# A change to a kernel

A Trainium2 kernel in raw Bass. Each change is traced through the code before it is run; then its result is given, and at the end why.

## The inputs

From the reference program:

~~~python
D_MODEL = 1024
BATCH = 1
SEQ = 512
DEPTH = 1
GRID_W = 64
CTX_LEN = 256
D_MIX = D_MODEL
ML_HEADS = 4
ML_HEAD_DIM = 128
ML_WIDTH = ML_HEADS * ML_HEAD_DIM
HG_HEADS = 4
HG_HEAD_DIM = 128
HG_WIDTH = HG_HEADS * HG_HEAD_DIM
ML_COLS = 4 * ML_WIDTH + 4 * ML_HEADS
HG_COLS = 5 * HG_WIDTH
IN_COLS = ML_COLS + HG_COLS
CONV_W = 3
D_FF = 2816
ML_CHUNK = 64
HG_CHUNK = 32
N_MOD = 6
EPS = 1e-6
F32 = jnp.float32
DEPTH_2 = 2
SB_HEADS = 4
SB_HEAD_DIM = 64
Q_BLOCK = 128
RET_HEADS = 4
RET_QK_DIM = 64
RET_V_DIM = 128
RET_CHUNK = 128
ROPE_BASE = 10000.0
POOL_GROUPS = 4
POOL_GROUP_DIM = 64
POOL_WINDOWS = (2, 4, 8, 16)
N_BRANCHES = 3
SB_W = SB_HEADS * SB_HEAD_DIM
RET_QK_W = RET_HEADS * RET_QK_DIM
RET_V_W = RET_HEADS * RET_V_DIM
POOL_W = POOL_GROUPS * POOL_GROUP_DIM
SPLITS = (SB_W, SB_W, SB_W, RET_QK_W, RET_QK_W, RET_V_W, RET_V_W, POOL_W, N_BRANCHES * D_MODEL)
D_IN = SB_W * 3 + RET_QK_W * 2 + RET_V_W * 2 + POOL_W + N_BRANCHES * D_MODEL
def setup_inputs(seed=0):
    out = dict(first_inputs(seed))
    for name, value in second_inputs(seed + 1).items():
        if name != "x":
            out[name + "_2"] = value
    return out
def setup_inputs(seed=0):
    import zlib
    import numpy as np
    out = dict(_drawn_inputs(seed))
    spreads = {}
    factors = {'mlstm_norm_w': 3.033,
     'hgrn_lb_logits': 8.0,
     'g_ffn1_2': 4.332,
     'pool_scale_2': 23.045,
     'g_ffn2_2': 38.364,
     'g_final_2': 22.72,
     'g_mix_2': 4.499}
    for name, (base, spread) in spreads.items():
        noise = np.random.default_rng([zlib.crc32(name.encode()), seed]).standard_normal(out[name].shape)
        drawn = base * np.exp(spread * noise) if base else spread * noise
        out[name] = __import__('jax').numpy.asarray(drawn.astype(out[name].dtype))
    for name, factor in factors.items():
        out[name] = (out[name] * factor).astype(out[name].dtype)
    return out
~~~

## The kernel

This version passes the check below. Parts that the changes do not touch are left out, as marked.

~~~python
from contextlib import ExitStack
import concourse.bass as bass
import numpy as np
from concourse import mybir
F32 = mybir.dt.float32
F32R = mybir.dt.float32r
U8 = mybir.dt.uint8
ALU = mybir.AluOpType
ACT = mybir.ActivationFunctionType
P = 128
D = 1024
KD = D // P
T = 512
# ... lines 14 to 17 left out
SLAB = 256
SB_HEADS, SB_DIM = 4, 64
RET_HEADS, RET_DIM = 4, 64
TT = T // P
# ... lines 22 to 29 left out
CT = 256
CTT = CT // P
TA = T + CT
TAT = TA // P
GRID = (T // 64, 64)
ML_HEADS, HG_HEADS = 4, 4
HEAD_DIM = 128
HEAD_SCALE = HEAD_DIM ** -0.5
ML_W = ML_HEADS * HEAD_DIM
# ... lines 39 to 59 left out
IN1_P, IN1_USE, IN1_CTX = [], [], []
uses_, ctx_uses_ = [0, 1], [0, 0]
for i_, (name_, _) in enumerate(IN1):
# ... lines 63 to 72 left out
    if i_ == 9:
        ML_USE = uses_[0]
# ... lines 75 to 87 left out
LATC = (slice(CT, TA), slice(0, T))
# ... lines 89 to 93 left out
def build(nc, io):
    with ExitStack() as ctx:
        base = [(nc.sbuf_base + 63) // 64 * 64]
        def place(name, shape, dt, at=None):
            size = int(np.prod(shape[1:])) * (1 if dt == U8 else 4)
            if at is None:
                at = base[0]
                base[0] = (at + size + 63) // 64 * 64
            return nc.alloc_sbuf_tensor_at(name, shape, dt, offset=at)
        def sem(name):
            return ctx.enter_context(nc.semaphore(name))
# ... lines 105 to 113 left out
        TILE = 4 * T
        uh = place("uh", [P, KF, T], F32R)
        ul = place("ul", [P, KF, T], F32R)
        scratch = base[0]
# ... lines 118 to 123 left out
        ident = place("ident", [P, P], F32)
        ones = place("ones", [P, P], F32)
        eps = place("eps", [P, 1], F32)
        col = place("col", [P, N_COL], F32)
        pad_at = (base[0] + 63) // 64 * 64
# ... lines 129 to 136 left out
        lb = place("lb", [P, 2, 4], F32)
# ... lines 138 to 143 stand in the diff
        cl = tile_at("cl", [P, KD, CT], 4, F32R)
        cx = tile_at("cx", [P, KD, CT], 8)
        modrow = [tile_at("modrow0", [2, 2 * D], 14), place("modrow1", [2, (N_MOD - 2) * D], F32, raw_at + 4 * 4 * 8 * SLAB)]
        cstd = tile_at("cstd", [P, CT], 12)
# ... lines 148 to 167 stand in the diff
        ym_l = tile_at("ym_l", [P, 4, T], 40, F32R)
        hq = tile_at("hq", [P, HG_HEADS, T], 8)
        hv = tile_at("hv", [P, TAT, ML_W], 12)
        hz = [tile_at(f"hz{d}", [P, HG_HEADS, TA], 18 + 6 * d) for d in range(2)]
        hg = tile_at("hg", [P, HG_HEADS, T], 0)
# ... lines 173 to 234 left out
        pm = [ctx.enter_context(nc.psum_tensor(f"pm{b}", [P, 2, T], F32)) for b in range(2)]
        pa = [ctx.enter_context(nc.psum_tensor(f"pa{b}", [P, T], F32)) for b in range(4)]
        raw_loaded = [sem("raw_loaded0"), sem("raw_loaded1")]
        hi_done, split_done, slab_used = sem("hi_done"), sem("split_done"), sem("slab_used")
        tick, vtick, stick, atick = sem("pool_tick"), sem("dve_tick"), sem("sync_tick"), sem("act_tick")
        pm_free = [sem("pm_free0"), sem("pm_free1")]
# ... lines 241 to 243 left out
        const_loaded, const_made = sem("const_loaded"), sem("const_made")
        x_loaded, ctx_loaded = sem("x_loaded"), sem("ctx_loaded")
        mod_row, mod_turned = sem("mod_row"), sem("mod_turned")
        mod_loaded, mod_used, mod_in, mod_done, lb_step, lb_exp = (
            [sem(f"mod_loaded{b}") for b in range(6)], sem("mod_used"), sem("mod_in"), sem("mod_done"), sem("lb_step"), sem("lb_exp"))
# ... lines 249 to 259 stand in the diff
        hdb, heab, hkq, ht_ready, ht_copied, hkv_ready, hs_done = (
            sem("hdb"), sem("heab"), sem("hkq"), sem("ht_ready"), sem("ht_copied"), sem("hkv_ready"), sem("hs_done"))
        hd_ready, hd_copied, hy_done, hx_exp, hx_up, hx_lo, ha_ready, ha_copied, ho_ready = (
            sem("hd_ready"), sem("hd_copied"), sem("hy_done"), sem("hx_exp"), sem("hx_up"), sem("hx_lo"), sem("ha_ready"), sem("ha_copied"),
# ... lines 264 to 282 left out
        def cols(name, at, n=1):
            return col[:, COL_AT[name] + at:COL_AT[name] + at + n]
        def mod_col(part, k, ctx_=0):
            return modc[:, KD * part + k, ctx_:ctx_ + 1]
        def live(d, j):
            return slice(P * j, T) if d == 0 else slice(0, P * j + P)
# ... lines 289 to 300 left out
        def mod_columns(bank, n):
            return bank[:, 0:2 * n].rearrange("p (t j) -> p t j", j=2)
        def chunk_blocks(ap, half):
# ... lines 304 to 311 stand in the diff
            return BASE_SLAB + l * (2 * FFN_SLABS + MIX_SLABS) + f * (FFN_SLABS + MIX_SLABS)
# ... lines 313 to 326 left out
        def _(sp):
# ... lines 328 to 346 left out
            for i, (name, c0) in enumerate(IN1):
# ... lines 348 to 351 left out
                if name == "gate":
                    src = io["w_in"][0].rearrange("(h k p) n -> h p k n", p=P, h=2)[i - 6][:, :, c0:c0 + P]
                    dst = raw[i % 2][:].rearrange("p k n -> p (k n)")[:, 0:KD // 2 * P].rearrange("p (k n) -> p k n", n=P)
# ... lines 355 to 432 left out
        @block.gpsimd
# ... lines 434 to 439 stand in the diff
            pool.sem_inc(slab_used, 2)
            def split(idx, b, loaded, n=8 * SLAB):
                pool.wait_ge(raw_loaded[b], 16 * loaded)
                pool.wait_ge(slab_used, idx - 1)
# ... lines 444 to 456 left out
            def mix(l):
# ... lines 458 to 465 left out
                    split(s0 + 13 + 4 * j, 1, n1 + 4 + 4 * j)
# ... lines 467 to 491 stand in the diff
                if n:
# ... lines 493 to 590 left out
        def _(act):
# ... lines 592 to 596 left out
            def norm_h(n, nh, src=x, W=T, hi=hh, shift=None, squares=True):
# ... lines 598 to 601 left out
                for k in range(KD):
                    act.wait_ge(hn_done, 8 * n + k + 1)
                    if shift is None:
# ... lines 605 to 615 stand in the diff
                act_root(act, 0, CT, cstd)
# ... lines 617 to 630 left out
                for i in range(4):
                    p = IN1_P[i]
                    act.wait_ge(slab_used, 2 + i + 1)
                    for t in range(2):
# ... lines 635 to 640 left out
                        if i >= 2:
                            if t == 1:
                                act.wait_ge(cpad_filled, 4 + i - 1)
                            nc.scalar.activation(cpad[t][:, 1:CT + 1], pa[p][:, CT * t:CT * t + CT], ACT.Copy).then_inc(
                                ctx_free[p] if t else cpad_filled, 1)
                    for t in range(2):
# ... lines 647 to 660 stand in the diff
                for g in range(4):
                    d = g // 2
                    dst = (GI, GF)[g % 2][d]
# ... lines 664 to 668 left out
                act.wait_ge(gsel_copied, 8)
                for d in range(2):
                    nc.scalar.activation(GT[d][:], GF[d][:], ACT.Abs).then_inc(gact, 1)
                    act.wait_ge(gact, 3 * d + 1)
# ... lines 673 to 728 stand in the diff
                    nc.scalar.activation(hf[d][:], hf[d][:], ACT.Ln).then_inc(hg_ln, 1)
                for i in range(10, IN1_SLABS):
                    name, e, p = IN1[i][0], i % 2, IN1_P[i]
                    if i == IN1_SLABS - 4:
# ... lines 733 to 739 stand in the diff
                            log_forget(1)
                        nc.scalar.activation(dst[:, 2 * e:2 * e + 2, :], pm[p][:], ACT.Silu).then_inc(pm_free[p], 1)
# ... lines 742 to 767 left out
                for lev in range(LEVELS * HG_N):
# ... lines 769 to 785 left out
# ... lines 786 to 798 stand in the diff
                norm_h(2, 2, shift=lambda k: mod_col(3, k))
                def take_centre(q, b, j):
                    act.wait_ge(slab_used, UP1_AT + 1 + b + 2 * j)
# ... lines 802 to 845 left out
            def mix(l):
# ... lines 847 to 900 left out
                def gate(g, j):
# ... lines 902 to 952 left out
        def dve_down(v, n, s1, add, low=None):
# ... lines 954 to 974 left out
        def dve_norm(v, n, nh, gain, out=None, src=x, W=T, hi=hh, lo=hl, shift=None):
# ... lines 976 to 979 left out
            def scaled(k):
                dst = hn[k % 2][:, 0:W] if out is None else out[:, k, :]
                if out is None and 8 * nh + k >= 2:
                    v.wait_ge(hl_done, 8 * nh + k - 1)
                nc.vector.scalar_tensor_tensor(dst, src[:, k, :], gain(k), (rstd if n else crstd)[:, 0:W], ALU.mult, ALU.mult).then_inc(hn_done, 1)
# ... lines 985 to 999 left out
        def _(v):
# ... lines 1001 to 1019 left out
            def conv_tile(c0, dst, w, taps):
                for n, (tap, view) in enumerate(taps):
                    if n:
                        v.wait_ge(conv_step, c0 + n)
                    if n == 0:
                        nc.vector.tensor_scalar(dst, view, w(tap), 1.0, ALU.mult, ALU.mult).then_inc(conv_step, 1)
                    else:
# ... lines 1027 to 1041 stand in the diff
                    v.wait_ge(pad_filled, i // 2 + 1)
                    if t:
                        v.wait_ge(pm_free[IN1_P[i // 2]], IN1_USE[i // 2] + 1)
# ... lines 1045 to 1054 left out
                for d in range(2):
# ... lines 1056 to 1063 left out
                    nc.vector.tensor_tensor(GI[d][:], GI[d][:], GT[d][:], ALU.subtract).then_inc(gstep, 1)
                    v.wait_ge(gstep, b + 3)
                    nc.vector.tensor_tensor_scan(GF[d][:, way], GI[d][:, way], GI[d][:, way], 0.0, ALU.max, ALU.max).then_inc(gstep, 1)
                    v.wait_ge(gstep, b + 4)
# ... lines 1068 to 1085 stand in the diff
                        pre(s + 1)
# ... lines 1087 to 1126 stand in the diff
            def hgrn():
                last_ctx = max(i for i, c in enumerate(IN1) if c[0] == "hv")
# ... lines 1129 to 1163 left out
                v.wait_ge(slab_used, 2 + IN1_SLABS)
                v.wait_ge(hep_done, 1)
                v.wait_ge(hgmask_loaded, 16)
                def output(h):
# ... lines 1168 to 1174 stand in the diff
# ... lines 1175 to 1333 left out
            def mix(l):
# ... lines 1335 to 1378 left out
                W = PAD + T
# ... lines 1380 to 1472 left out
            return nc.tensor.matmul(out, wl, ah, start=False, stop=stop)
# ... lines 1474 to 1480 stand in the diff
                pe.wait_ge(sq_added, 8 * n + KD)
                nc.tensor.matmul(pa[0][:, 0:W], ones[:], (std if n else cstd)[:, 0:W], start=True, stop=True).then_inc(sq_summed, 1)
# ... lines 1483 to 1591 left out
            def mod_turn(row, bank, n):
# ... lines 1593 to 1601 stand in the diff
                for g in range(4):
                    if g:
                        pe.wait_ge(gsel_copied, 2 * g - 1)
                    nc.tensor.matmul(pa[2][0:4, :], ident[0:16, 4 * g:4 * g + 4], gall[:, 0:T], start=True, stop=True).then_inc(gsel_ready, 1)
# ... lines 1606 to 1611 left out
                for d in range(2):
                    pe.wait_ge(gstep, 6 * d + 3)
                    for t in range(TAT):
                        at = LATC[d].start + P * t if t < TT else CTXC[d].start + P * (t - TT)
# ... lines 1616 to 1623 stand in the diff
                pe.wait_ge(pm_free[1], IN1_USE[5] + 1)
                def scores(s):
                    h, i = s // TAT, s % TAT
                    if s >= 2:
# ... lines 1628 to 1667 stand in the diff
                    pe.wait_ge(ctx_free[p], ctx_uses_[p])
# ... lines 1669 to 1678 left out
                def output(h):
                    n = 2 * h + 1
                    pe.wait_ge(hs_done, 5 * n + 5)
                    pe.wait_ge(ha_copied, LEVELS * (n + 1))
# ... lines 1683 to 1689 stand in the diff
                        nc.tensor.matmul(o, hv[:, c, P * h:P * h + P], ah[h % 2][:, cs], start=True, stop=False)
# ... lines 1691 to 1694 left out
                for lev in range(LEVELS * HG_N):
# ... lines 1696 to 1719 left out
                    if m == 4:
                        pe.wait_ge(ht_copied, 2 * n + 2)
                        for u, c in enumerate(HG_ORDER[d]):
                            o = pm[0][:, 1, P * u:P * u + P] if u < 4 else pa[3][:, P:2 * P]
                            last = nc.tensor.matmul(o, ktok[:, u, :], hv[:, c, P * h:P * h + P], start=True, stop=True)
                        last.then_inc(hkv_ready, 1)
# ... lines 1726 to 1738 stand in the diff
                pe.wait_ge(mod_in, 1)
# ... lines 1740 to 1746 left out
                for i in range(11, IN1_SLABS):
# ... lines 1748 to 1754 stand in the diff
                    pe.wait_ge(pm_free[b], OUT1_USE + i // 2)
# ... lines 1756 to 1923 left out
def constants():
# ... lines 1925 to 1942 left out
    lg = np.log(1.0 - 2.0 ** (-5.0 - np.arange(RET_HEADS, dtype=np.float64)))
    diff = (np.arange(T)[None, :] - np.arange(P)[:, None]).astype(np.float64)
# ... lines 1945 to 1951 stand in the diff
        for m in range(LEVELS):
            level = (s >> (m + 1) == t >> (m + 1)) & (s >> m & 1 == 0) & (t >> m & 1 == 1)
            queries = np.arange(P) >> m & 1 == 1 - d
# ... lines 1955 to 1960 left out
def packed(g):
    gate = np.zeros((4, P), np.float32)
# ... lines 1963 to 1984 left out
~~~

## The check

Each version is built for the chip and then run in the instruction-level simulator with its race detector on. The run must end, and the outputs must be finite and agree with the reference within bounds. A version can fail by a data race, a semaphore race, a deadlock, NaN or inf, wrong values, a read of memory that it has not written, or a refusal by the build. The simulator fills memory that was never written with NaN and refuses most reads of bytes that still belong to an earlier tile. The race detector takes semaphore waits and drains, with what follows from them, as order. Queue order serves between TensorE's matmuls and transposes, except in the row-tile case below; on another engine it does not order a compute instruction's write after an earlier compute instruction's read, whatever the distance. It also counts as data races, when nothing orders them, two engines on one PSUM bank and 32-partition quadrant, reads included; two matmuls from different row tiles of one tiling mode into one bank and quadrant; and two Pool instructions in which different Q7 cores both read or both write the same 16 partitions, the cores being counted from each operand's start partition. A wait on an engine's compute instruction covers its earlier compute instructions. Most reads of SBUF or PSUM bytes last written under another tensor's name are refused, padding included.

## Change 1, to the kernel above

~~~diff
--- before.py
+++ after.py
@@ -138,6 +138,9 @@
         om = place("om", [P, 2, 4], F32)
         oms = place("oms", [P, 2, 4], F32)
         gcol = place("gcol", [P, 2, TAT, ML_HEADS], F32)
+        VW = HEAD_DIM + 1
+        nought = place("nought", [1, 2 * VW], mybir.dt.bfloat16)
+        emt = place("emt", [P, 2, TT, ML_HEADS], F32)
         def tile_at(name, shape, n, dt=F32):
             return place(name, shape, dt, int(arena + n * TILE))
         ch = tile_at("ch", [P, KD, CT], 0, F32R)
@@ -148,20 +151,24 @@
         crstd = tile_at("crstd", [P, CT], 12.5)
         mq = tile_at("mq", [P, ML_HEADS, T], 8)
         mk = tile_at("mk", [P, ML_HEADS, TA], 12)
-        mv = tile_at("mv", [P, TAT, ML_W], 18)
-        mo = tile_at("mo", [P, ML_HEADS, T], 24)
-        GI = [tile_at(f"gi{d}", [4, TA], 28 + 1.5 * d) for d in range(2)]
-        GF = [tile_at(f"gf{d}", [4, TA], 31 + 1.5 * d) for d in range(2)]
-        GT = [tile_at(f"gt{d}", [4, TA], 34 + 1.5 * d) for d in range(2)]
-        gall = tile_at("gall", [16, TA], 37)
-        wt = [[tile_at(f"wt{d}{b}", [P, T], 38.5 + 2 * d + b) for b in range(2)] for d in range(2)]
-        bsel = tile_at("bsel", [4, ML_HEADS, P], 42.5)
-        mlmask = tile_at("mlmask", [P, 2, P], 43.5)
+        mv = tile_at("mv", [P, TAT, ML_HEADS, VW], 18)
+        mo = tile_at("mo", [P, ML_HEADS, T], 24.0625)
+        GI = [tile_at(f"gi{d}", [4, TA], 28.0625 + 1.5 * d) for d in range(2)]
+        GF = [tile_at(f"gf{d}", [4, TA], 31.0625 + 1.5 * d) for d in range(2)]
+        GT = [tile_at(f"gt{d}", [4, TA], 34.0625 + 1.5 * d) for d in range(2)]
+        gall = tile_at("gall", [16, TA], 37.0625)
+        wt = [[tile_at(f"wt{d}{b}", [P, T], 37.0625 + 2 * d + b) for b in range(2)] for d in range(2)]
+        bsel = tile_at("bsel", [4, ML_HEADS, P], 41.0625)
+        mlmask = tile_at("mlmask", [P, 2, P], 42.0625)
+        nmb = [[tile_at("nmb00", [P, T], 28.0625), tile_at("nmb01", [P, T], 29.0625)], [tile_at("nmb10", [P, T], 30.0625), tile_at("nmb11", [P, T], 34.0625)]]
         aw = [[place(f"aw{d}{b}", [P, T], F32, scratch + (2 * d + b) * TILE) for b in range(2)] for d in range(2)]
-        dnb = [place(f"dnb{d}", [P, T], F32, scratch + (4 + d) * TILE) for d in range(2)]
-        asum = [place(f"asum{d}", [P, T], F32, pad_at + d * TILE) for d in range(2)]
-        nmb = [tile_at(f"nmb{d}", [P, T], 30 + 7 * d) for d in range(2)]
-        dab = [tile_at(f"dab{d}", [P, T], 28 + d) for d in range(2)]
+        mlraw = place("mlraw", [P, 2, TT, VW], F32, pad_at)
+        ysum = place("ysum", [P, TT, HEAD_DIM], F32, scratch + 4 * TILE)
+        ysq = place("ysq", [P, TT, HEAD_DIM], F32, scratch + 5 * TILE)
+        den = place("den", [P, 2, TT], F32)
+        rec = place("rec", [P, 2, TT], F32)
+        yss = place("yss", [P, TT], F32)
+        yrs = place("yrs", [P, TT], F32)
         cacc = [place(f"cacc{t}", [P, TA], F32, scratch + 2 * t * TILE) for t in range(2)]
         cpad = [place(f"cpad{t}", [P, CT + 2], F32, scratch + 4 * TILE + t * (TILE + 64) // 1) for t in range(2)]
         ym_h = tile_at("ym_h", [P, 4, T], 36, F32R)
@@ -249,11 +256,12 @@
         ctx_free = [sem("ctx_free0"), sem("ctx_free1")]
         pad_zeroed, pad_filled, cpad_filled, conv_step, conv_silu = (
             sem("pad_zeroed"), sem("pad_filled"), sem("cpad_filled"), sem("conv_step"), sem("conv_silu"))
-        gsel_ready, gsel_copied, gact, gstep, gdn, gtr, gcol_done = (
-            sem("gsel_ready"), sem("gsel_copied"), sem("gact"), sem("gstep"), sem("gdn"), sem("gtr"), sem("gcol_done"))
-        mb_ready, mb_copied, ms_ready, w_pre, w_exp, a_made, a_masked, a_added, nd_acc, den_ready, den_abs, ml_h = (
-            sem("mb_ready"), sem("mb_copied"), sem("ms_ready"), sem("w_pre"), sem("w_exp"), sem("a_made"), sem("a_masked"), sem("a_added"), sem("nd_acc"), sem("den_ready"),
-            sem("den_abs"), sem("ml_h"))
+        gsel_ready, gsel_copied, gact, gstep, gtr, gcol_done = (
+            sem("gsel_ready"), sem("gsel_copied"), sem("gact"), sem("gstep"), sem("gtr"), sem("gcol_done"))
+        mb_ready, mb_copied, ms_ready, w_pre, w_exp, w_rest, a_made, nd_acc = (
+            sem("mb_ready"), sem("mb_copied"), sem("ms_ready"), sem("w_pre"), sem("w_exp"), sem("w_rest"), sem("a_made"), sem("nd_acc"))
+        ml_den, ml_scaled, ml_sum, ml_sq, ml_ss, ml_rstd, ml_unit, ml_turned, ml_h = (
+            sem("ml_den"), sem("ml_scaled"), sem("ml_sum"), sem("ml_sq"), sem("ml_ss"), sem("ml_rstd"), sem("ml_unit"), sem("ml_turned"), sem("ml_h"))
         t_sq, t_ss, t_std, t_step, t_hi, t_done = sem("t_sq"), sem("t_ss"), sem("t_std"), sem("t_step"), sem("t_hi"), sem("t_done")
         hgmask_loaded, hg_sig, hg_step, hg_ln, hep_done = (
             sem("hgmask_loaded"), sem("hg_sig"), sem("hg_step"), sem("hg_ln"), sem("hep_done"))
@@ -304,8 +312,12 @@
             return ap.rearrange("p (c b w) -> p c b w", c=TT, w=2 * half)
         def query_part(d, half):
             return slice(0, half) if d else slice(half, 2 * half)
-        def head_sq(e, h):
-            return (hz[0] if e else mk)[:, h, 0:T]
+        def head_sq(h):
+            return hz[0][:, h, 0:T]
+        def beside(d, j):
+            return slice(P * j + P, T) if d == 0 else slice(0, P * j)
+        def rests(h, j, d):
+            return 6 * h + sum(1 for j2 in range(TT) for d2 in range(2) if (j2, d2) <= (j, d) and beside(d2, j2).stop > beside(d2, j2).start)
         def halves(ap, w):
             return ap.rearrange("p (n w) -> p n w", w=w)
         def ffn_slab(l, f):
@@ -434,6 +446,8 @@
         def _(pool):
             nc.gpsimd.memset(ones[:], 1.0).then_inc(const_made, 1)
             nc.gpsimd.memset(eps[:], EPS).then_inc(const_made, 1)
+            nc.gpsimd.memset(mv[:, :, :, HEAD_DIM:], 1.0).then_inc(const_made, 1)
+            nc.gpsimd.memset(nought[:], 0.0).then_inc(const_made, 1)
             for b in range(2):
                 nc.gpsimd.memset(pad[b][:], 0.0).then_inc(pad_zeroed, 1)
             pool.sem_inc(split_done, 2)
@@ -467,25 +481,8 @@
                 with pool.Fori(0, 2) as j:
                     split(s0 + 26 + 2 * j, 0, n0 + 9 + j)
                     split(s0 + 27 + 2 * j, 1, n1 + 17 + j)
-            def denominators():
-                for h in range(ML_HEADS):
-                    for i in range(1, TAT):
-                        for d in range(2):
-                            s, n = TAT * h + i, 10 * h + 2 * (i - 1) + d
-                            if i == 1:
-                                pool.wait_ge(a_made, 2 * s + d + 1)
-                                if h:
-                                    pool.wait_ge(den_ready, 2 * h - 1 + d)
-                                nc.gpsimd.tensor_tensor(asum[d][:], aw[d][(s - 1) % 2][:], aw[d][s % 2][:], ALU.add).then_inc(a_added, 1)
-                            else:
-                                pool.wait_ge(a_masked, 8 * h + 2 * (i - 2) + d + 1)
-                                pool.wait_ge(a_added, n - 1)
-                                c = live(d, i - 2)
-                                nc.gpsimd.tensor_tensor(asum[d][:, c], asum[d][:, c], aw[d][s % 2][:, c], ALU.add).then_inc(a_added, 1)
             pool.wait_ge(mod_used, MOD_FIRST)
             for i, (name, _) in enumerate(IN1):
-                if i == 12:
-                    denominators()
                 split(2 + i, i % 2, i // 2 + 1, KD // 2 * P if name == "gate" else 8 * SLAB)
             def chunk_end(n):
                 h, d = n // 2, n % 2
@@ -605,11 +602,11 @@
                         nc.scalar.activation(hi[:, k, :], hn[k % 2][:, 0:W], ACT.Copy).then_inc(hh_done, 1)
                     else:
                         nc.scalar.activation(hi[:, k, :], hn[k % 2][:, 0:W], ACT.Identity, bias=shift(k)).then_inc(hh_done, 1)
-            def head_square(e, h, y4):
-                nc.scalar.activation(head_sq(e, h), y4[:, h, :], ACT.Square).then_inc(t_sq, 1)
-            def head_root(e, h, bank):
-                act.wait_ge(t_ss, 4 * e + h + 1)
-                nc.scalar.activation(head_sq(e, h), bank, ACT.Sqrt, bias=eps[:], scale=1.0 / HEAD_DIM).then_inc(t_std, 1)
+            def head_square(h, y4):
+                nc.scalar.activation(head_sq(h), y4[:, h, :], ACT.Square).then_inc(t_sq, 1)
+            def head_root(h, bank):
+                act.wait_ge(t_ss, h + 1)
+                nc.scalar.activation(head_sq(h), bank, ACT.Sqrt, bias=eps[:], scale=1.0 / HEAD_DIM).then_inc(t_std, 1)
             def first():
                 act.wait_ge(ctx_loaded, 16)
                 act_squares(act, 0, cx, CT)
@@ -647,14 +644,21 @@
                         act.wait_ge(conv_step, CONV_AT[2 * i + t + 1])
                         dst, w = (mq[:, 2 * i + t, :], T) if i < 2 else (mk[:, 2 * i + t - 4, :], TA)
                         nc.scalar.activation(dst, cacc[t][:, 0:w], ACT.Silu).then_inc(conv_silu, 1)
-                def tokens(i, dst, e):
+                def tokens(i, lat, ctx_):
                     p = IN1_P[i]
                     act.wait_ge(slab_used, 2 + i + 1)
-                    c = slice(SLAB * e, SLAB * e + SLAB)
-                    nc.scalar.activation(dst[:, 0:TT, c], pm[p][:].rearrange("p a (b c) -> p (a b) c", b=2), ACT.Copy).then_inc(pm_free[p], 1)
-                    nc.scalar.activation(dst[:, TT:TAT, c], pa[p][:].rearrange("p (b c) -> p b c", b=2), ACT.Copy).then_inc(ctx_free[p], 1)
+                    nc.scalar.activation(lat, pm[p][:].rearrange("p a (b c) -> p (a b) c", b=2), ACT.Copy).then_inc(pm_free[p], 1)
+                    nc.scalar.activation(ctx_, pa[p][:].rearrange("p (b c) -> p b c", b=2), ACT.Copy).then_inc(ctx_free[p], 1)
+                def values(i, e):
+                    p = IN1_P[i]
+                    act.wait_ge(slab_used, 2 + i + 1)
+                    hs = slice(2 * e, 2 * e + 2)
+                    nc.scalar.activation(mv[:, 0:TT, hs, 0:HEAD_DIM], pm[p][:].rearrange("p a (b h c) -> p (a b) h c", b=2, h=2), ACT.Copy).then_inc(
+                        pm_free[p], 1)
+                    nc.scalar.activation(mv[:, TT:TAT, hs, 0:HEAD_DIM], pa[p][:].rearrange("p (b h c) -> p b h c", b=2, h=2), ACT.Copy).then_inc(
+                        ctx_free[p], 1)
                 for e in range(2):
-                    tokens(4 + e, mv, e)
+                    values(4 + e, e)
                 act.wait_ge(slab_used, 2 + 8)
                 nc.scalar.activation(gall[:, 0:T], pm[0][0:16, 0, :], ACT.Copy).then_inc(pm_free[0], 1)
                 nc.scalar.activation(gall[:, T:TA], pa[0][0:16, 0:CT], ACT.Copy).then_inc(ctx_free[0], 1)
@@ -673,56 +677,76 @@
                     nc.scalar.activation(GT[d][:], GT[d][:], ACT.Exp, scale=-1.0).then_inc(gact, 1)
                     act.wait_ge(gact, 3 * d + 2)
                     nc.scalar.activation(GT[d][:], GT[d][:], ACT.Ln, bias=1.0).then_inc(gact, 1)
-                for d in range(2):
-                    act.wait_ge(gstep, 6 * d + 6)
-                    nc.scalar.activation(GT[d][:, LATC[d]], GT[d][:, LATC[d]], ACT.Exp, scale=-1.0).then_inc(gdn, 1)
                 act.wait_ge(gtr, 1)
                 nc.scalar.activation(gcol[:], pa[2][:, 0:2 * TAT * ML_HEADS].rearrange("p (d t h) -> p d t h", d=2, h=ML_HEADS),
                                      ACT.Copy).then_inc(gcol_done, 1)
+                act.wait_ge(gtr, 2)
+                nc.scalar.activation(emt[:], pa[3][:, 0:2 * TT * ML_HEADS].rearrange("p (d t h) -> p d t h", d=2, h=ML_HEADS),
+                                     ACT.Exp, scale=-1.0).then_inc(gcol_done, 1)
                 for e in range(2):
                     p = IN1_P[8 + e]
                     act.wait_ge(slab_used, 2 + 8 + e + 1)
                     nc.scalar.activation(mo[:, 2 * e:2 * e + 2, :], pm[p][:], ACT.Sigmoid).then_inc(pm_free[p], 1)
-                act.wait_ge(gcol_done, 1)
+                nc.scalar.preload_act_table_set("natural_log_exp_and_others")
+                def maxima(h):
+                    for d in range(2):
+                        act.wait_ge(mb_ready, 2 * h + d + 1)
+                        if h >= 2:
+                            act.wait_ge(w_exp, 12 * (h - 1))
+                            act.wait_ge(w_rest, 6 * (h - 1))
+                            act.wait_ge(w_pre, 8 * (h - 1))
+                        nc.scalar.activation(nmb[h % 2][d][:], pa[2 + d][:], ACT.Copy).then_inc(mb_copied, 1)
+                def weights(h, i):
+                    s = TAT * h + i
+                    for d in range(2):
+                        r, w, n = 2 * s + d, wt[d][s % 2], nmb[h % 2][d]
+                        act.wait_ge(mb_copied, 2 * h + d + 1)
+                        if s >= 2:
+                            act.wait_ge(a_made, r - 3)
+                        if i < 2:
+                            nc.scalar.activation(w[:], n[:], ACT.Exp, scale=-1.0, bias=gcol[:, d, TT + i, h:h + 1]).then_inc(w_exp, 1)
+                            continue
+                        j = i - 2
+                        c, dg = beside(d, j), slice(P * j, P * j + P)
+                        if c.stop > c.start:
+                            nc.scalar.activation(w[:, c], n[:, c], ACT.Exp, scale=-1.0, bias=gcol[:, d, j, h:h + 1]).then_inc(w_rest, 1)
+                        act.wait_ge(w_pre, 8 * h + 2 * j + d + 1)
+                        nc.scalar.activation(w[:, dg], w[:, dg], ACT.Exp, scale=-1.0).then_inc(w_exp, 1)
+                def taken(h):
+                    for d in range(2):
+                        act.wait_ge(nd_acc, 12 * h + 10 + d + 1)
+                        if h:
+                            act.wait_ge(ml_sum, TT * h)
+                        nc.scalar.activation(mlraw[:, d].rearrange("p (a b) c -> p a (b c)", b=2), pm[d][:, :, 0:2 * VW], ACT.Copy).then_inc(pm_free[d], 1)
+                def scaled(h):
+                    act.wait_ge(ml_den, 3 * h + 3)
+                    if h:
+                        act.wait_ge(ml_turned, h)
+                    for t in range(TT):
+                        nc.scalar.activation(ysum[:, t, :], mlraw[:, 0, t, 0:HEAD_DIM], ACT.Copy, scale=rec[:, 0, t:t + 1]).then_inc(ml_scaled, 1)
+                def squared(h):
+                    act.wait_ge(ml_sum, TT * h + TT)
+                    if h:
+                        act.wait_ge(ml_ss, h)
+                    nc.scalar.activation(ysq[:], ysum[:], ACT.Square).then_inc(ml_sq, 1)
+                def rooted(h):
+                    act.wait_ge(ml_ss, h + 1)
+                    if h:
+                        act.wait_ge(ml_unit, h)
+                    nc.scalar.activation(yrs[:], yss[:], ACT.Ln, bias=eps[:], scale=1.0 / HEAD_DIM).then_inc(ml_rstd, 1)
+                    act.wait_ge(ml_rstd, 2 * h + 1)
+                    nc.scalar.activation(yrs[:], yrs[:], ACT.Exp, scale=-0.5).then_inc(ml_rstd, 1)
+                act.wait_ge(gcol_done, 2)
+                maxima(0)
                 for h in range(ML_HEADS):
-                    for d in range(2):
-                        n = 2 * h + d
-                        act.wait_ge(mb_ready, 2 * n + 1)
-                        if h:
-                            act.wait_ge(ml_h, 5 * (n - 2) + 1)
-                        nc.scalar.activation(dnb[d][:], pa[2 + d][:], ACT.Copy).then_inc(mb_copied, 1)
-                        act.wait_ge(mb_ready, 2 * n + 2)
-                        if h:
-                            act.wait_ge(w_exp, 12 * h - 1 + d)
-                            act.wait_ge(w_pre, 8 * h - 1 + d)
-                        nc.scalar.activation(nmb[d][:], pa[2 + d][:], ACT.Copy).then_inc(mb_copied, 1)
                     for i in range(TAT):
-                        s = TAT * h + i
-                        for d in range(2):
-                            n, r = 2 * h + d, 2 * s + d
-                            if i < 2:
-                                act.wait_ge(mb_copied, 2 * n + 2)
-                                if r >= 4:
-                                    act.wait_ge(a_made, r - 3)
-                                nc.scalar.activation(wt[d][s % 2][:], nmb[d][:], ACT.Exp, scale=-1.0,
-                                                     bias=gcol[:, d, TT + i, h:h + 1]).then_inc(w_exp, 1)
-                            else:
-                                act.wait_ge(w_pre, 8 * h + 2 * (i - 2) + d + 1)
-                                c = live(d, i - 2)
-                                nc.scalar.activation(wt[d][s % 2][:, c], wt[d][s % 2][:, c], ACT.Exp, scale=-1.0).then_inc(w_exp, 1)
-                        if h and i == 1:
-                            act.wait_ge(ml_h, 10 * h)
-                            head_square(0, h - 1, mq)
-                        if h and i == 4:
-                            head_root(0, h - 1, pa[2][:])
-                    for d in range(2):
-                        act.wait_ge(den_ready, 2 * h + d + 1)
-                        if h:
-                            act.wait_ge(ml_h, 5 * (2 * h - 2 + d) + 5)
-                        nc.scalar.activation(dab[d][:], pm[d][:, 1, :], ACT.Abs).then_inc(den_abs, 1)
-                act.wait_ge(ml_h, 5 * 2 * ML_HEADS)
-                head_square(0, ML_HEADS - 1, mq)
-                head_root(0, ML_HEADS - 1, pa[2][:])
+                        weights(h, i)
+                        if h and i < 4:
+                            (taken, scaled, squared, rooted)[i](h - 1)
+                        if i == 4 and h + 1 < ML_HEADS:
+                            maxima(h + 1)
+                for step in (taken, scaled, squared, rooted):
+                    step(ML_HEADS - 1)
                 act.wait_ge(t_done, 1)
                 def log_forget(d):
                     act.wait_ge(hg_step, 2 + 19 * d + 8)
@@ -733,7 +757,8 @@
                         log_forget(0)
                     act.wait_ge(slab_used, 2 + i + 1)
                     if name == "hv":
-                        tokens(i, hv, e)
+                        c = slice(SLAB * e, SLAB * e + SLAB)
+                        tokens(i, hv[:, 0:TT, c], hv[:, TT:TAT, c])
                     elif name in ("hq", "hg"):
                         dst = hq if name == "hq" else hg
                         if i == IN1_SLABS - 2:
@@ -786,13 +811,13 @@
                     h = n // 2
                     if h and n % 2 == 0 and m == 4:
                         act.wait_ge(pm_free[0], HG_USE + h)
-                        head_square(1, h - 1, hq)
+                        head_square(h - 1, hq)
                     if h and n % 2 == 1 and m == 0:
-                        head_root(1, h - 1, pm[0][:, 0, :])
+                        head_root(h - 1, pm[0][:, 0, :])
                 mod_rest(HG_N - 1)
                 act.wait_ge(pm_free[0], OUT1_USE)
-                head_square(1, HG_HEADS - 1, hq)
-                head_root(1, HG_HEADS - 1, pm[0][:, 0, :])
+                head_square(HG_HEADS - 1, hq)
+                head_root(HG_HEADS - 1, pm[0][:, 0, :])
                 act.wait_ge(x_mixed, OUT1_SLABS)
                 for p in range(2):
                     act.wait_ge(pm_free[p], UP1_USE)
@@ -1027,15 +1052,14 @@
                         nc.vector.scalar_tensor_tensor(dst, view, w(tap), dst, ALU.mult, ALU.add).then_inc(conv_step, 1)
             def windows(src):
                 return [(3 * dy + dx, src[:, dy:dy + GRID[0], dx:dx + GRID[1]]) for dy in range(3) for dx in range(3)]
-            def head_norm(e, h, y4, gate, norm):
-                g = 4 * e + h
-                v.wait_ge(t_std, g + 1)
-                nc.vector.reciprocal(head_sq(e, h), head_sq(e, h)).then_inc(t_step, 1)
-                v.wait_ge(t_step, 3 * g + 1)
-                nc.vector.scalar_tensor_tensor(y4[:, h, :], y4[:, h, :], cols(norm, h), head_sq(e, h), ALU.mult, ALU.mult).then_inc(t_step, 1)
-                v.wait_ge(t_step, 3 * g + 2)
+            def head_norm(h, y4, gate, norm):
+                v.wait_ge(t_std, h + 1)
+                nc.vector.reciprocal(head_sq(h), head_sq(h)).then_inc(t_step, 1)
+                v.wait_ge(t_step, 3 * h + 1)
+                nc.vector.scalar_tensor_tensor(y4[:, h, :], y4[:, h, :], cols(norm, h), head_sq(h), ALU.mult, ALU.mult).then_inc(t_step, 1)
+                v.wait_ge(t_step, 3 * h + 2)
                 nc.vector.tensor_tensor(y4[:, h, :], y4[:, h, :], gate[:, h, :], ALU.mult).then_inc(t_step, 1)
-                v.wait_ge(t_step, 3 * g + 3)
+                v.wait_ge(t_step, 3 * h + 3)
             def mlstm():
                 for i in range(8):
                     t, c0 = i % 2, CONV_AT[i]
@@ -1068,18 +1092,45 @@
                     nc.vector.tensor_tensor(GT[d][:], GT[d][:], GF[d][:], ALU.add).then_inc(gstep, 1)
                     v.wait_ge(gstep, b + 5)
                     nc.vector.tensor_scalar_max(GT[d][:], GT[d][:], -80.0).then_inc(gstep, 1)
-                v.wait_ge(gcol_done, 1)
+                v.wait_ge(gcol_done, 2)
                 def pre(s):
-                    h, i = s // TAT, s % TAT
-                    if i < 2:
+                    h, j = s // TAT, s % TAT - 2
+                    if j < 0:
                         return
+                    dg = slice(P * j, P * j + P)
                     for d in range(2):
-                        n, r = 2 * h + d, 2 * s + d
-                        v.wait_ge(mb_copied, 2 * n + 2)
-                        v.wait_ge(a_made, r - 3)
-                        c = live(d, i - 2)
-                        nc.vector.tensor_scalar(wt[d][s % 2][:, c], nmb[d][:, c], gcol[:, d, i - 2, h:h + 1], 0.0,
-                                                ALU.subtract, ALU.max).then_inc(w_pre, 1)
+                        v.wait_ge(mb_copied, 2 * h + d + 1)
+                        v.wait_ge(a_made, 2 * s + d - 3)
+                        nc.vector.scalar_tensor_tensor(wt[d][s % 2][:, dg], nmb[h % 2][d][:, dg], gcol[:, d, j, h:h + 1], mlmask[:, d, :],
+                                                       ALU.subtract, ALU.max).then_inc(w_pre, 1)
+                def denominator(h):
+                    for d in range(2):
+                        v.wait_ge(pm_free[d], ML_USE + h + 1)
+                    if h:
+                        v.wait_ge(ml_sum, TT * h)
+                    nd = mlraw[:, :, :, HEAD_DIM]
+                    nc.vector.scalar_tensor_tensor(den[:], nd, -1.0, nd, ALU.mult, ALU.max).then_inc(ml_den, 1)
+                    v.wait_ge(ml_den, 3 * h + 1)
+                    nc.vector.tensor_tensor(den[:], den[:], emt[:, :, :, h], ALU.max).then_inc(ml_den, 1)
+                    v.wait_ge(ml_den, 3 * h + 2)
+                    nc.vector.reciprocal(rec[:], den[:]).then_inc(ml_den, 1)
+                def both(h):
+                    for t in range(TT):
+                        v.wait_ge(ml_scaled, TT * h + t + 1)
+                        nc.vector.scalar_tensor_tensor(ysum[:, t, :], mlraw[:, 1, t, 0:HEAD_DIM], rec[:, 1, t:t + 1], ysum[:, t, :], ALU.mult, ALU.add).then_inc(
+                            ml_sum, 1)
+                def sums(h):
+                    v.wait_ge(ml_sq, h + 1)
+                    if h:
+                        v.wait_ge(ml_rstd, 2 * h)
+                    nc.vector.tensor_reduce(yss[:], ysq[:], mybir.AxisListType.X, ALU.add).then_inc(ml_ss, 1)
+                def unit(h):
+                    v.wait_ge(ml_rstd, 2 * h + 2)
+                    nc.vector.tensor_tensor(ysum[:], ysum[:], yrs[:].rearrange("p (t o) -> p t o", o=1).to_broadcast([P, TT, HEAD_DIM]), ALU.mult).then_inc(
+                        ml_unit, 1)
+                def gated_head(h):
+                    v.wait_ge(ml_turned, h + 1)
+                    nc.vector.scalar_tensor_tensor(mq[:, h, :], pa[2][:], cols("ml_norm", h), mo[:, h, :], ALU.mult, ALU.mult).then_inc(ml_h, 1)
                 for s in range(TAT * ML_HEADS):
                     h, i = s // TAT, s % TAT
                     if s + 1 < TAT * ML_HEADS:
@@ -1087,40 +1138,23 @@
                     for d in range(2):
                         r = 2 * s + d
                         v.wait_ge(ms_ready, s + 1)
-                        v.wait_ge(w_exp, r + 1)
+                        if i < 2:
+                            v.wait_ge(w_exp, r + 1)
+                            c = slice(0, T)
+                        else:
+                            v.wait_ge(w_exp, r + 1)
+                            v.wait_ge(w_rest, rests(h, i - 2, d))
+                            c = live(d, i - 2)
                         if s >= 2:
                             v.wait_ge(nd_acc, r - 3)
-                            h2, i2 = (s - 2) // TAT, (s - 2) % TAT
-                            v.wait_ge(a_added, 10 * h2 + 2 * max(i2 - 1, 0) + d + 1)
-                        c = slice(0, T) if i < 2 else live(d, i - 2)
-                        a = aw[d][s % 2]
-                        nc.vector.scalar_tensor_tensor(a[:, c], pa[s % 2][:, c], HEAD_SCALE, wt[d][s % 2][:, c], ALU.mult, ALU.mult).then_inc(a_made, 1)
-                        if i >= 2:
-                            v.wait_ge(a_made, r + 1)
-                            dg = slice(P * (i - 2), P * (i - 1))
-                            nc.vector.tensor_tensor(a[:, dg], a[:, dg], mlmask[:, d, :], ALU.mult).then_inc(a_masked, 1)
-                    if h and i == 4:
-                        head_norm(0, h - 1, mq, mo, "ml_norm")
-                    if i == TAT - 1:
-                        for d in range(2):
-                            n = 2 * h + d
-                            b = 5 * n
-                            v.wait_ge(den_abs, n + 1)
-                            v.wait_ge(nd_acc, 12 * h + 10 + d + 1)
-                            v.wait_ge(mb_copied, 2 * n + 1)
-                            nc.vector.tensor_tensor(dab[d][:], dab[d][:], dnb[d][:], ALU.max).then_inc(ml_h, 1)
-                            v.wait_ge(ml_h, b + 1)
-                            nc.vector.reciprocal(dab[d][:], dab[d][:]).then_inc(ml_h, 1)
-                            v.wait_ge(ml_h, b + 2)
-                            dst = dab[d][:] if d else mq[:, h, :]
-                            nc.vector.tensor_tensor(dst, pm[d][:, 0, :], dab[d][:], ALU.mult).then_inc(pm_free[d], 1)
-                            v.wait_ge(pm_free[d], ML_USE + h + 1)
-                            v.sem_inc(ml_h, 2)
-                            if d:
-                                nc.vector.tensor_tensor(mq[:, h, :], mq[:, h, :], dab[d][:], ALU.add).then_inc(ml_h, 1)
-                            else:
-                                v.sem_inc(ml_h, 1)
-                head_norm(0, ML_HEADS - 1, mq, mo, "ml_norm")
+                        nc.vector.scalar_tensor_tensor(aw[d][s % 2][:, c], pa[s % 2][:, c], HEAD_SCALE, wt[d][s % 2][:, c], ALU.mult, ALU.mult).then_inc(a_made, 1)
+                    if h and i < 4:
+                        (denominator, both, sums, unit)[i](h - 1)
+                    if h and i == 5:
+                        gated_head(h - 1)
+                for step in (denominator, both, sums, unit, gated_head):
+                    step(ML_HEADS - 1)
+                v.wait_ge(ml_h, ML_HEADS)
                 nc.vector.tensor_copy(ym_h[:], mq[:]).then_inc(t_hi, 1)
                 v.wait_ge(t_hi, 1)
                 nc.vector.tensor_tensor(ym_l[:], mq[:], ym_h[:].bitcast(F32), ALU.subtract).then_inc(t_done, 1)
@@ -1168,7 +1202,7 @@
                     v.wait_ge(ho_ready, h + 1)
                     nc.vector.tensor_copy(hq[:, h, :], pm[0][:, 0, :]).then_inc(pm_free[0], 1)
                 def hgrn_norm(h):
-                    head_norm(1, h, hq, hg, "hg_norm")
+                    head_norm(h, hq, hg, "hg_norm")
                     nc.vector.tensor_copy(yh_h[:, h, 0:T], hq[:, h, :]).then_inc(t_hi, 1)
                     v.wait_ge(t_hi, h + 2)
                     nc.vector.tensor_tensor(yh_l[:, h, 0:T], hq[:, h, :], yh_h[:, h, 0:T].bitcast(F32), ALU.subtract).then_inc(t_done, 1)
@@ -1474,7 +1508,7 @@
         @block.tensor
         def _(pe):
             pe.wait_ge(const_loaded, 16 * 4)
-            pe.wait_ge(const_made, 2)
+            pe.wait_ge(const_made, 4)
             def norm(n, W=T):
                 if n:
                     pe.wait_ge(std_done, n)
@@ -1593,9 +1627,9 @@
                 for t in range(n):
                     last = nc.tensor.transpose(bank[:, 2 * t:2 * t + 2], row[:, P * t:P * t + P], ident[0:2, 0:2])
                 last.then_inc(mod_turned, 1)
-            def head_sum(e, h, bank):
-                pe.wait_ge(t_sq, 4 * e + h + 1)
-                nc.tensor.matmul(bank, ones[:], head_sq(e, h), start=True, stop=True).then_inc(t_ss, 1)
+            def head_sum(h, bank):
+                pe.wait_ge(t_sq, h + 1)
+                nc.tensor.matmul(bank, ones[:], head_sq(h), start=True, stop=True).then_inc(t_ss, 1)
             def mlstm():
                 pe.wait_ge(pm_free[0], IN1_USE[6] + 1)
                 pe.wait_ge(ctx_free[0], IN1_CTX[6] + 1)
@@ -1616,8 +1650,13 @@
                         o = (d * TAT + t) * ML_HEADS
                         last = nc.tensor.transpose(pa[2][:, o:o + ML_HEADS], GI[d][:, at:at + P], ident[0:4, 0:4])
                 last.then_inc(gtr, 1)
-                pe.wait_ge(gcol_done, 1)
-                pe.wait_ge(gdn, 2)
+                for d in range(2):
+                    pe.wait_ge(gstep, 6 * d + 6)
+                    for t in range(TT):
+                        o = (d * TT + t) * ML_HEADS
+                        last = nc.tensor.transpose(pa[3][:, o:o + ML_HEADS], GT[d][:, LATC[d].start + P * t:LATC[d].start + P * t + P], ident[0:4, 0:4])
+                last.then_inc(gtr, 1)
+                pe.wait_ge(gcol_done, 2)
                 pe.wait_ge(conv_silu, 8)
                 pe.wait_ge(ctx_free[0], IN1_CTX[6] + 1)
                 pe.wait_ge(ctx_free[1], IN1_CTX[5] + 1)
@@ -1628,40 +1667,48 @@
                         pe.wait_ge(a_made, 2 * s - 2)
                     at = T + P * i if i < 2 else P * (i - 2)
                     nc.tensor.matmul(pa[s % 2][:], mk[:, h, at:at + P], mq[:, h, :], start=True, stop=True).then_inc(ms_ready, 1)
+                def maxima(h):
+                    for d in range(2):
+                        if h >= 1:
+                            pe.wait_ge(mb_copied, 2 * h + d - 1)
+                        if h >= 3:
+                            pe.wait_ge(ml_h, h - 2)
+                        nc.tensor.matmul(pa[2 + d][:], bsel[:, h, :], GF[d][:, LATC[d]], start=True, stop=True).then_inc(mb_ready, 1)
+                def turned(h):
+                    pe.wait_ge(ml_unit, h + 1)
+                    pe.wait_ge(mb_copied, 2 * min(h + 2, ML_HEADS - 1) + 1)
+                    if h:
+                        pe.wait_ge(ml_h, h)
+                    for t in range(TT):
+                        last = nc.tensor.transpose(pa[2][:, P * t:P * t + P], ysum[:, t, :], ident[:])
+                    last.then_inc(ml_turned, 1)
+                maxima(0)
                 scores(0)
                 for h in range(ML_HEADS):
-                    for d in range(2):
-                        n = 2 * h + d
-                        if h:
-                            pe.wait_ge(mb_copied, 2 * n - 2)
-                        if h >= 2:
-                            pe.wait_ge(t_std, h - 1)
-                        nc.tensor.matmul(pa[2 + d][:], bsel[:, h, :], GT[d][:, LATC[d]], start=True, stop=True).then_inc(mb_ready, 1)
-                        pe.wait_ge(mb_copied, 2 * n + 1)
-                        nc.tensor.matmul(pa[2 + d][:], bsel[:, h, :], GF[d][:, LATC[d]], start=True, stop=True).then_inc(mb_ready, 1)
                     for i in range(TAT):
                         s = TAT * h + i
                         if s + 1 < TAT * ML_HEADS:
                             scores(s + 1)
                         for d in range(2):
-                            r = 2 * s + d
                             if i == 0:
                                 pe.wait_ge(pm_free[d], ML_USE + h)
-                            if i < 2:
-                                pe.wait_ge(a_made, r + 1)
-                                c, st_ = slice(0, T), TT + i
-                            else:
-                                pe.wait_ge(a_masked, 8 * h + 2 * (i - 2) + d + 1)
-                                c, st_ = live(d, i - 2), i - 2
-                            a = aw[d][s % 2][:, c]
-                            nc.tensor.matmul(pm[d][:, 0, c], mv[:, st_, P * h:P * h + P], a, start=i == 0, stop=i == TAT - 1).then_inc(nd_acc, 1)
-                        if h and i == 3:
-                            head_sum(0, h - 1, pa[2][:])
-                    for d in range(2):
-                        pe.wait_ge(a_added, 10 * h + 8 + d + 1)
-                        nc.tensor.matmul(pm[d][:, 1, :], ones[:], asum[d][:], start=True, stop=True).then_inc(den_ready, 1)
+                                for b in range(2):
+                                    nc.tensor.matmul(pm[d][:, b, 0:2 * VW], nought[:, 0:P], nought[:], start=True, stop=False)
+                            pe.wait_ge(a_made, 2 * s + d + 1)
+                            st_ = TT + i if i < 2 else i - 2
+                            for t in range(TT):
+                                if i >= 2 and (t < i - 2 if d == 0 else t > i - 2):
+                                    continue
+                                end = t % 2 == 1 and i == (2 + t if d == 0 else TAT - 1)
+                                last = nc.tensor.matmul(pm[d][:, t // 2, VW * (t % 2):VW * (t % 2) + VW], aw[d][s % 2][:, P * t:P * t + P], mv[:, st_, h, :],
+                                                        start=False, stop=end)
+                            last.then_inc(nd_acc, 1)
+                        if i == 3 and h + 1 < ML_HEADS:
+                            maxima(h + 1)
+                        if h and i == 5:
+                            turned(h - 1)
                 in1(10)
-                head_sum(0, ML_HEADS - 1, pa[2][:])
+                turned(ML_HEADS - 1)
             def hgrn():
                 for p in range(2):
                     pe.wait_ge(pm_free[p], HG_USE)
@@ -1683,7 +1730,7 @@
                     pe.wait_ge(hkq, 2 * n + 2)
                     if h:
                         pe.wait_ge(pm_free[0], HG_USE + h)
-                        pe.wait_ge(t_std, 4 + h)
+                        pe.wait_ge(t_std, h)
                     for c in range(TT):
                         cs = slice(P * c, P * c + P)
                         o = pm[0][:, 0, cs]
@@ -1726,13 +1773,13 @@
                     if d == 1 and m == 5 and h + 1 < HG_HEADS:
                         diagonal(h + 1)
                     if h and d == 0 and m == 5:
-                        head_sum(1, h - 1, pm[0][:, 0, :])
+                        head_sum(h - 1, pm[0][:, 0, :])
                     for _ in range(MOD_REST[m]):
                         next(rest)
                 output(HG_HEADS - 1)
                 pe.wait_ge(mod_row, 2 + HG_N)
                 mod_turn(modrow[1], pm[1][:, 0, :], MOD_TILES - MOD_TILES1)
-                head_sum(1, HG_HEADS - 1, pm[0][:, 0, :])
+                head_sum(HG_HEADS - 1, pm[0][:, 0, :])
             def first():
                 norm(0, CT)
                 norm(1)
@@ -1748,7 +1795,7 @@
                     in1(i)
                 hgrn()
                 pe.wait_ge(t_done, 1)
-                pe.wait_ge(t_std, 8)
+                pe.wait_ge(t_std, HG_HEADS)
                 for i in range(OUT1_SLABS):
                     b = i % 2
                     pe.wait_ge(split_done, OUT1_AT + i + 1)
@@ -1945,7 +1992,7 @@
     dec = np.where(diff[:, None, :] >= 0, np.exp(np.maximum(diff, 0)[:, None, :] * lg[None, :, None]), 0.0)
     c["c_decay"] = np.ascontiguousarray(dec.astype(f))
     c["c_bsel"] = np.ascontiguousarray(np.repeat(np.eye(ML_HEADS, dtype=f)[:, :, None], P, 2))
-    c["c_mlmask"] = np.ascontiguousarray(np.stack([(i <= j), (i >= j)], 1).astype(f))
+    c["c_mlmask"] = np.ascontiguousarray(np.where(np.stack([(i <= j), (i >= j)], 1), 0.0, 1e30).astype(f))
     levels = []
     for d in range(2):
         s, t = (i, j) if d == 0 else (j, i)
~~~

### Trace

1. The hunks in order.
 - Allocation: adds `nought`, `emt`, `mlraw`, `ysum`, `ysq`, `den`, `rec`, `yss`, `yrs`. `mv` gets 129 columns per head, the following arena tiles move by 0.0625 of a tile or more, and `nmb` becomes four buffers.
 - Semaphores: `gdn`, `a_masked`, `a_added`, `den_ready` and `den_abs` go; `w_rest` and the `ml_*` chain arrive.
 - Helpers: `head_sq` loses `e`; `beside` and `rests` are added.
 - Pool: two memsets added, `denominators` removed.
 - ACT: `values`, `emt`, a table preload, `maxima`, `weights`, `taken`, `scaled`, `squared`, `rooted`.
 - DVE: new `pre`, `denominator`, `both`, `sums`, `unit`, `gated_head`; the masking multiply goes.
 - PE: `const_made` 4, transposes into `pa[3]`, `maxima`, `turned`, and token-major products in `pm`.
 - hgrn: norm counts drop by 4. Constants: the mask becomes 0 or 1e30.

2. Arena, with TILE = 2048 bytes. `mv` is 6*4*129*4 = 12384 bytes, 6.047 tiles, ending at 24.047; `mo` starts at 24.0625. GI covers 28.0625 to 31.0625, GF to 34.0625, GT to 37.0625. `gall` (1.5 tiles) lies under `wt[0]`; the four tiles of `wt` end at 41.0625. `bsel` ends at 42.0625 and `mlmask` at 42.5625, inside 44. `nmb00`, `nmb01` and `nmb10` lie over GI, `nmb11` over GT[0]. GF, read until the last `maxima`, is untouched. `mlraw` needs 4128 bytes at `pad_at`, against 4096 for the old `asum`; two padded 10x66 fp32 images would need 5280. The pad declarations are left out. The growth outside the arena is about 1.5 KiB.

3. Do the early ones survive? Pool writes only `mv[:, :, :, HEAD_DIM:]`; `values` writes `0:HEAD_DIM`. The visible early tiles are `ch` and `cl` 0 to 8, `cx` 8 to 12, `cstd` and `crstd` 12 to 13, and `modrow0`, 8192 bytes, 14 to 18. None reaches 18. The readers are matmuls behind `pe.wait_ge(const_made, 4)`, which also covers `nought`. Everything is written under the name `mv`. This closes.

4. Gate reuse. PE transposes GI, increments `gtr`, then waits `gstep` 6d+6 for GT and transposes into `pa[3]`. ACT copies `pa[2]` after `gtr` 1 and exponentiates `pa[3]` after 2. The GT clamp at -80 bounds `emt` by e^80, finite. The first `maxima` on PE waits `gcol_done` 2, so both banks are free, and every GI and GT reader precedes the `nmb` writes through `mb_ready`. `gall` readers precede `wt[0]` the same way.

5. PSUM accumulation. Each `pm[d]` bank holds two 129-column outputs, 258 of 512 fp32. Could the second clear the first's bits? No: the zero matmul alone uses `start=True`, over all 258 columns, and the products use `start=False`. The Trainium skill's PSUM page says such writes add where the bit is set; the zero write sets them. For d=0, t=1 stops at i=3 and t=3 at i=5, after t=2's last at i=4. For d=1, t=1 and t=3 both stop at i=5, after t=0 and t=2. No later write enters a stopped bank. The K=1 bf16 operands agree with each other, and the output is fp32.

6. Weights. For h=0, s=2, DVE `pre` waits `a_made` 1 and 2, then writes columns 0:128 of `wt[d][0]`. ACT writes the rest for d=0 (128:512, `w_rest` 1); for d=1 `beside` is empty. Then the diagonal follows `w_pre`. `rests(0,0,0)=1`, `rests(0,0,1)=1`, and `rests(0,3,1)=6`, matching three nonempty pieces per direction. In the middle, h=1, s=8, gives 7. In the last trip, h=3, j=3, d=1 gives 24. The mask gives exp(-1e30)=0 on dead entries and the old clamp elsewhere. Outside the diagonal the running maximum is at least the gate, so the exponent is not positive.
   `aw` reuse waits `nd_acc` r-3, exactly product s-2 of that d. PE reads only `live` columns.

7. `nmb` reuse. `maxima(2)` overwrites head 0's pair after `w_exp` 12, `w_rest` 6, `w_pre` 8, the full count of head 0. `maxima(3)` waits 24, 12 and 16. That includes ACT's own reads, as the detector demands.

8. Bank `pa[2]`. PE order is maxima(1), maxima(2), turned(0), maxima(3), turned(1), turned(2), turned(3). `maxima(2)` waits `mb_copied` 3. `turned(0)` waits `mb_copied` 5, the copy of maxima(2) d=0. `maxima(3)` waits `mb_copied` 5 and `ml_h` 1, DVE's read of turned(0). `turned(1)` waits `mb_copied` 7 and `ml_h` 1; `turned(2)` waits `ml_h` 2. So ACT's copy and DVE's read never share the bank at one time. In `pm`, `taken` waits `nd_acc` 12h+11+d; d=1 is another pair of banks. The next zero matmul waits `pm_free`.

9. Epilogue buffers. `taken(h)` waits `ml_sum` 4h; each `ml_sum` follows its `ml_scaled`, so ACT's and DVE's reads of `mlraw` are done. `rec` is rewritten after the same `ml_sum`. `den`: its reciprocal reached ACT by `ml_den` and returned by `ml_scaled`. `ysum`: `scaled(h)` waits `ml_turned` h; `unit` follows `ml_sq` through `ml_rstd`. `ysq` waits `ml_ss`, `yss` waits `ml_rstd` 2h, `yrs` waits `ml_unit` h. Each write after a read has a return path. `scaled` reads `rec` after `ml_den` 3h+3.

10. Deadlock, middle trip h=2. ACT: weights(2,0), taken(1) needing `nd_acc` 23 and 24. PE gives these after `a_made` 24, which needs only ACT's earlier work. DVE at (2,0) gets `w_exp` before `denominator(1)`. ACT scaled(1) then follows weights(2,1), squared(1) follows weights(2,2), rooted(1) follows weights(2,3). DVE `both`, `sums`, `unit` stand after the matching products. PE's turned(1) at i=5 needs unit(1) at i=3 and ACT maxima(3) at i=4. DVE's gated_head(1) follows its `a_made` at i=5. For the last trip the tail order on all three engines is the same chain. No cycle appears.

11. Values. A [source, query] stationary tile times [source, 129] gives [query, value and sum]. `(nd * -1) max nd` is the absolute value, then the max with `emt`. Both directions add; the square sum over 128, Ln and Exp(-0.5) give the inverse root. The transpose restores [dim, token], so `cols("ml_norm", h)` and `mo` line up. Ln and Exp share the set named in the preload, by the ScalarE page of the Trainium skill.

12. Tail and hgrn. `v.wait_ge(ml_h, ML_HEADS)` precedes `ym_h`. It overlaps `wt` and GT[1]; DVE's `wt` reads return through `nd_acc` and `pm_free`. `ym_l` covers `mlmask` and `bsel`; their reads return through `w_pre`/`w_exp` and `mb_copied`. `in1(10)` comes after PE waited `a_made` 48. In hgrn, `t_std` h replaces 4+h and the final wait is `HG_HEADS`, with `t_sq`, `t_ss` and `t_step` shifted alike. Removing Pool's sums leaves no printed wait on `a_added`, `den_ready` or `gdn`. Each head still increments each `pm_free` once, so later use counts stand.

13. Builder surface: `preload_act_table_set`, `to_broadcast` on a size-1 dim, `Copy` with a pointer scale, and `tensor_reduce` argument order. The Trainium skill does not settle these signatures. No operand seen breaks an engine or memory rule: the new Pool writes are SBUF, and the DVE PSUM read has one PSUM tensor.

14. Weighing: no fault was found. The riskiest new access is PE's transpose into `pa[2]` between the maxima copies. It closes by `pe.wait_ge(mb_copied, 2 * min(h + 2, ML_HEADS - 1) + 1)` with the `ml_h` waits. What remains is the left-out pad and counter lines and the builder calls. A pass is the forecast.

Verdict before the run: it passes the check (chance of passing: 80 in 100).

### Result

The version passed the check. It also gave the right result on a Trainium2 chip.

## Why change 1 passed

A near version deadlocked:

~~~text
DeadlockException: Deadlock detected!
simulate(): machine quiescent with 14 timeline(s) still parked — deadlock:
  The program has branches, so an instruction said to be still to come may never run.
  Core 0: PE is stuck at I-10404 (EventSemaphore, just before kernel.py:1505): t_std (Sem169) is 4 and must be >= 8. Everything found on this core that adds to it has run; ACT I-2807 (Activation, kernel.py:609) is the last in program order.
  Core 0: ACT is stuck at I-2810 (EventSemaphore, just before kernel.py:568): x_mixed (Sem194) is 0 and must be >= 4. DVE I-5299 (Ten
~~~

From that version to this one:

~~~diff
--- before.py
+++ after.py
@@ -1796,5 +1796,5 @@
                 hgrn()
                 pe.wait_ge(t_done, 1)
-                pe.wait_ge(t_std, 8)
+                pe.wait_ge(t_std, HG_HEADS)
                 for i in range(OUT1_SLABS):
                     b = i % 2
~~~

The rule comes from the code: a `wait_ge` can pass only if the increments on its semaphore reach its value.

`t_std` is raised only by `head_root`. Before the change it ran for four mLSTM heads and four HGRN heads, so the last wait was for 8. The change moves the mLSTM norm to `ml_rstd` and `ml_unit`. That leaves four `head_root` calls: three inside the level loop and one for `HG_HEADS - 1`. `pe.wait_ge(t_std, HG_HEADS)` asks for exactly 4, and `output` asks for h, at most 3.

The near version differs only in keeping 8. Its message states the rest: PE parks with `t_std` at 4, "must be >= 8", everything that adds to it has run, and the last in program order is an ACT Activation. That wait stands before the `OUT1_SLABS` loop, so the output products never start. ACT, at `act.wait_ge(x_mixed, OUT1_SLABS)`, then sees `x_mixed` at 0 of 4.

The other risky place, `pa[2]` shared by `maxima` and `turned`, is held by the `mb_copied` and `ml_h` waits. For example, `turned(0)` waits for `mb_copied` 5 and `maxima(3)` for `ml_h` 1. A version without those waits was not run. The chip run also gave the right result.

The trace in hindsight. Step 12 decided it: "the final wait is `HG_HEADS`", with the other norm counters shifted alike. It gave no total for `t_std`; the recount is 3 + 1 = 4 increments. Step 10 found no cycle and step 8 ordered `pa[2]`; the pass agrees with both.



Step 13 left the builder calls open, and the build accepted them. Step 2 left the pad declarations open, and step 3 wrote "This closes" after looking only at the visible early tiles. The passing run shows that nothing there broke the check for `mlraw` at `pad_at` or for the early write of the ones column in `mv`.

To carry over. When a change moves some heads off a shared counting semaphore, count the increments that remain and compare every absolute wait on it with that total, including waits in later phases such as the one before the output projection.
